# A change to a kernel

A Trainium2 kernel in Tile. Each change is traced through the code before it is run; then its result is given, and at the end why.

## The inputs

From the reference program:

~~~python
D_MODEL = 1024
BATCH = 1
SEQ = 256
DEPTH = 2
GRID_W = 64
CTX_LEN = 256
D_MIX = D_MODEL
F_GROUPS = 4
F_GROUP_DIM = 64
F_WIDTH = F_GROUPS * F_GROUP_DIM
MLA_HEADS = 8
QK_NOPE_DIM = 64
QK_ROPE_DIM = 32
V_HEAD_DIM = 64
MLA_WIDTH = MLA_HEADS * V_HEAD_DIM
Q_LORA_RANK = 256
KV_LORA_RANK = 128
CONV_WIDTH = D_MIX - F_WIDTH - MLA_WIDTH
CONV_KERNEL = 31
D_IN = F_WIDTH + Q_LORA_RANK + KV_LORA_RANK + QK_ROPE_DIM + 2 * CONV_WIDTH
SPLITS = (F_WIDTH,
          F_WIDTH + Q_LORA_RANK,
          F_WIDTH + Q_LORA_RANK + KV_LORA_RANK,
          F_WIDTH + Q_LORA_RANK + KV_LORA_RANK + QK_ROPE_DIM)
D_FF = 4 * D_MODEL
N_MOD = 6
ROPE_BASE = 10000.0
ROPE_AXIS_DIM = QK_ROPE_DIM // 2
ATTN_SCALE = (QK_NOPE_DIM + QK_ROPE_DIM) ** -0.5
Q_BLOCK = 128
EPS = 1e-6
DEPTH_2 = 1
N_BRANCH = 3
MIX_W = D_MODEL // 2
RWKV_HEAD = 64
RWKV_HEADS = MIX_W // RWKV_HEAD
RWKV_DECAY_RANK = 64
RWKV_A_RANK = 64
RWKV_G_RANK = 128
RWKV_GN_EPS = RWKV_HEAD * 1e-5
S5_GROUP = 16
def setup_inputs(seed=0):
    out = dict(first_inputs(seed))
    for name, value in second_inputs(seed + 1).items():
        if name != "x":
            out[name + "_2"] = value
    return out
def setup_inputs(seed=0):
    import zlib
    import numpy as np
    out = dict(_drawn_inputs(seed))
    spreads = {}
    factors = {'norm1_g': 3.886,
     'q_norm_g': 8.0,
     'kv_norm_g': 8.0,
     'b_dw': 8.0,
     'conv_ln_g': 4.95,
     'conv_ln_b': 8.0,
     'norm_mix_2': 3.165,
     'rw_w_up_2': 2.75,
     'rw_a0_2': 5.663,
     'rw_k_k_2': 64.0,
     'rw_k_a_2': 7.025,
     'rw_ln_w_2': 37.313,
     'rw_ln_b_2': 41.993,
     's5_a_re_2': 64.0,
     's5_a_im_2': 38.024,
     's5_b_re_2': 52.368,
     's5_b_im_2': 54.104,
     's5_c_re_2': 54.04,
     's5_c_im_2': 52.2,
     's5_log_step_2': 42.744,
     's5_b_glu_2': 64.0,
     'gla_norm_2': 7.646,
     'norm_mem_2': 8.0,
     'norm_xattn_2': 8.0,
     'norm_ffn_2': 17.091,
     'ffn_conv_b_2': 17.455,
     'norm_final_2': 7.968}
    for name, (base, spread) in spreads.items():
        noise = np.random.default_rng([zlib.crc32(name.encode()), seed]).standard_normal(out[name].shape)
        drawn = base * np.exp(spread * noise) if base else spread * noise
        out[name] = __import__('jax').numpy.asarray(drawn.astype(out[name].dtype))
    for name, factor in factors.items():
        out[name] = (out[name] * factor).astype(out[name].dtype)
    return out
~~~

## The kernel

This version passes the check below. Parts that the changes do not touch are left out, as marked.

~~~python
from contextlib import ExitStack
import numpy as np
import concourse.bacc as bacc
import concourse.bass as bass
import concourse.tile as tile
from concourse import mybir
from concourse.bass_utils import run_bass_kernel_spmd
F32 = mybir.dt.float32
F32R = mybir.dt.float32r
U32 = mybir.dt.uint32
AF = mybir.ActivationFunctionType
ALU = mybir.AluOpType
AX = mybir.AxisListType
PSUM = bass.MemoryType.PSUM
P = 128
T = 256
D = 1024
KD = D // P
HEADS = 8
DECAY = float(np.exp(-0.5))
def pack_w(w, kt, mc):
    m = w.shape[1]
    return np.ascontiguousarray(
        w.reshape(kt, P, m // mc, mc).transpose(2, 1, 0, 3).reshape(m // mc, P, kt * mc)
    )
def cols(v):
    return v.reshape(-1, P).T
def feat(a):
    return a.T.reshape(-1, P, a.shape[0]).transpose(1, 0, 2)
def constants():
# ... lines 31 to 38 left out
    for g in range(2):
        s = slice(g * 64, g * 64 + 64)
        bd[s, 0, s] = np.cos(a64) / 128.0
        bd[s, 1, s] = np.sin(a64) / 128.0
# ... lines 43 to 47 left out
    inv = (10000.0 ** (-np.arange(0, 16, 2, dtype=np.float32) / 16)).astype(np.float32)
    row = (n // 64).astype(np.float32)
    col = (n % 64).astype(np.float32)
    ang = np.concatenate([row[:, None] * inv, col[:, None] * inv], axis=-1).astype(np.float64)
# ... lines 52 to 90 left out
C_OFF, C_ARR, C_LEN = constants()
# ... lines 92 to 117 left out
W_OUT_CHUNK = 256
# ... lines 119 to 187 left out
class Prog:
    def __init__(self, nc, tc, a, voff, es, dump=None):
        self.nc, self.tc, self.a, self.voff, self.es = nc, tc, a, voff, es
        self.n = 0
        self.dump_to = dump
        pool = es.enter_context(tc.tile_pool(name="const", bufs=1))
        self.cp = pool
        self.cst = {"a": pool.tile([P, C_LEN["a"]], F32, name="cst_a")}
        nvec = sum(n for _, n in voff.values())
        self.vec = pool.tile([P, nvec], F32, name="vec")
        self.wp = es.enter_context(tc.tile_pool(name="wp", bufs=1))
        self.ps = es.enter_context(tc.tile_pool(name="ps", bufs=1, space=PSUM))
        self.sm = es.enter_context(tc.tile_pool(name="sm", bufs=8))
        self.x2 = [pool.tile([P, T], F32, name=f"x2_{m}") for m in range(KD)]
    def nm(self, s):
        self.n += 1
        return f"{s}_{self.n}"
    def c(self, name):
        p, o, n = C_OFF[name]
        return self.cst[p][:, o:o + n]
    def load_cst(self, part, pool):
        self.cst[part] = pool.tile([P, C_LEN[part]], F32, name="cst_" + part)
        o = sum(C_LEN[q] for q in C_LEN if q < part)
        self.nc.sync.dma_start(self.cst[part], self.a["cst"][:, o:o + C_LEN[part]])
    def v(self, name):
        o, n = self.voff[name]
        return self.vec[:, o:o + n]
    def eps(self, k):
        return self.c("eps")[:, k:k + 1]
    def mark(self, label):
        pass
    def dump(self, name, ap):
        if self.dump_to is not None and name in self.dump_to:
            self.nc.sync.dma_start(self.a[name], ap)
    def psum(self, tag="mm", bufs=3):
        return self.ps.tile([P, 512], F32, tag=tag, bufs=bufs, name=self.nm(tag))
    RAW, HL = 3, 3
    def raw(self, src, f):
        w = self.wp.tile([P, 2048], F32, tag="raw", bufs=self.RAW, name=self.nm("raw"))
        self.nc.sync.dma_start(w[:, :f], src)
        return w
    def wsplit(self, src, kt, mc):
        nc = self.nc
        w = self.raw(src, kt * mc)
        kh = max(1, 1024 // mc)
        parts = []
        for k0 in range(0, kt, kh):
            s, e = k0 * mc, min(kt, k0 + kh) * mc
            h = self.wp.tile([P, 1024], F32R, tag="wh", bufs=self.HL, name=self.nm("wh"))
            l = self.wp.tile([P, 1024], F32R, tag="wl", bufs=self.HL, name=self.nm("wl"))
            nc.scalar.copy(h[:, :e - s], w[:, s:e])
            nc.vector.tensor_sub(l[:, :e - s], w[:, s:e], h[:, :e - s].bitcast(F32))
            parts.append((h, l))
        def block(k, c, n=P):
            h, l = parts[k // kh]
            o = (k % kh) * mc + c
            return h[:, o:o + n], l[:, o:o + n]
        return block
    def split(self, src, hi, lo):
        self.nc.scalar.copy(hi, src)
        self.nc.vector.tensor_sub(lo, src, hi.bitcast(F32))
    def mm3(self, out, lh, ll, rh, rl, start, stop):
        mm = self.nc.tensor.matmul
        mm(out, lh, rh, start=start, stop=False)
        mm(out, lh, rl, start=False, stop=False)
        mm(out, ll, rh, start=False, stop=stop)
    def linear(self, w, kt, mc, rhs, n, evac, chunks=None, m0=0, lead=False):
        chunks = range(w.shape[0]) if chunks is None else chunks
        m = m0
        for ci in chunks:
            wb = self.wsplit(w[ci], kt, mc)
            if lead and ci == chunks[0]:
                nj = mc // P
                nn = [n(m + j) if callable(n) else n for j in range(nj)]
                pss = [self.psum() for _ in range(nj)]
                for k in range(kt):
                    rh, rl = rhs[k]
                    for j, ps in enumerate(pss):
                        self.mm3(ps[:, :nn[j]], *wb(k, j * P), rh[:, :nn[j]], rl[:, :nn[j]], k == 0, k == kt - 1)
                for ps in pss:
                    evac(m, ps)
                    m += 1
                continue
            for j in range(mc // P):
                nn = n(m) if callable(n) else n
                ps = self.psum()
                for k in range(kt):
                    rh, rl = rhs[k]
                    self.mm3(ps[:, :nn], *wb(k, j * P), rh[:, :nn], rl[:, :nn], k == 0, k == kt - 1)
                evac(m, ps)
                m += 1
    def rstd(self, tiles, n, dim, eps, ones="ones", out=None):
        nc = self.nc
        sqs = []
        for t in tiles:
            sq = self.tmp(n, "sq")
            nc.scalar.activation(sq, t, AF.Square)
            if len(tiles) > 2 and len(sqs) == 1 and t is not tiles[-1]:
                nc.gpsimd.tensor_add(sqs[0], sqs[0], sq)
            else:
                sqs.append(sq)
        ps = self.psum("ax")
        for k, sq in enumerate(sqs):
            nc.tensor.matmul(ps[:, :n], self.c(ones), sq, start=k == 0, stop=k == len(sqs) - 1)
        r = out if out is not None else self.tmp(n, "rstd")
        nc.scalar.activation(r, ps[:, :n], AF.Ln, bias=self.eps(eps), scale=1.0 / dim)
        nc.scalar.activation(r, r, AF.Exp, scale=-0.5)
        return r
    def stt(self, out, in0, s, in1, op0=ALU.mult, op1=ALU.mult):
        self.nc.vector.scalar_tensor_tensor(out, in0, s, in1, op0=op0, op1=op1)
    def tmp(self, n, name="tmp"):
        return self.tp.tile([P, self.NT], F32, tag="tmp", bufs=self.NTMP, name=self.nm(name))[:, :n]
    def hlt(self, n, name="hl"):
        return self.ap.tile([P, 2, n], F32R, tag="hl", bufs=self.NHL, name=self.nm(name))
    def hl(self, n, name="hl"):
        t = self.hlt(n, name)
        return t[:, 0, :], t[:, 1, :]
    def modulation(self, l):
        nc = self.nc
        mod = self.mods[l]
        w = self.a[f"w_mod{l}"]
        for r in range(3):
            self.mark(f"mod{l}")
            ps = self.psum("ax")
            for k in range(KD):
                raw = self.raw(w[r, k], 2048)
                for g in range(4):
                    nc.tensor.matmul(ps[32 * g:32 * g + 32, :], self.cs[:, k, :], raw[:, g * 512:g * 512 + 512],
                                     start=k == 0, stop=k == KD - 1, tile_position=(0, 32 * g))
                if k < KD - 1:
                    yield
                    self.mark(f"mod{l}")
            row = self.tmp(512, "mrow")
            nc.scalar.copy(row, ps)
            pt = self.psum("ax")
            for b in range(4):
                nc.tensor.transpose(pt[:, b * P:b * P + P], row[:, b * P:b * P + P], self.c("ident"))
            bm = self.v(f"b_mod{l}")[:, 16 * r:16 * r + 16].rearrange("p (g b) -> p b g", g=4)
            pv = pt.rearrange("p (b g e) -> p b g e", b=4, g=4)
            for i in range(2):
                nc.vector.tensor_add(
                    mod[:, i, 16 * r:16 * r + 16].rearrange("p (g b) -> p b g", g=4), pv[:, :, :, i], bm)
            yield
    def fill(self, n):
        for _ in range(n):
            while self.filler:
                try:
                    next(self.filler[0])
                    break
                except StopIteration:
                    self.filler.pop(0)
        self.mark("after_fill")
    def scale1(self, mod, chunk, g, name):
        s1 = self.cp.tile([P, 2, KD], F32, name=name)
        for i in range(2):
            self.stt(s1[:, i, :], mod[:, i, 8 * chunk:8 * chunk + 8], 1.0, g, ALU.add, ALU.mult)
        return s1
    def norm_mod(self, mod, s1, shift, streams):
        nc = self.nc
        n = T * len(streams)
        r = self.rstd([t[:, :n] for t in self.x], n, D, 0)
        out = []
        for k in range(KD):
            hi, lo = self.hl(512)
            t = self.tmp(n)
            for i in streams:
                s = slice(i * T, i * T + T)
                sh = mod[:, i, 8 * shift + k:8 * shift + k + 1]
                self.stt(t[:, s], self.x[k][:, s], s1[:, i, k:k + 1], r[:, s])
                nc.scalar.activation(hi[:, s], t[:, s], AF.Identity, bias=sh)
                self.stt(lo[:, s], t[:, s], sh, hi[:, s].bitcast(F32), ALU.add, ALU.subtract)
            out.append((hi, lo))
        return out
    def resid(self, mod, gate, streams):
        def evac(m, ps):
            for i in streams:
                s = slice(i * T, i * T + T)
                self.stt(self.x[m][:, s], ps[:, s], mod[:, i, 8 * gate + m:8 * gate + m + 1], self.x[m][:, s],
                         ALU.mult, ALU.add)
        return evac
    def softmax_T(self, ps, n, scale, ptp, q):
        nc = self.nc
        mx = self.sm.tile([P, 1], F32, tag="mx", name=self.nm("mx"))
        nc.vector.reduce_max(mx, ps[:, :n], axis=AX.X, negate=True)
        mb = self.sm.tile([P, 1], F32, tag="mb", name=self.nm("mb"))
        nc.vector.tensor_scalar_mul(mb, mx, scale)
        p = self.tmp(512, "prob")
        s = self.sm.tile([P, 1], F32, tag="sum", name=self.nm("sum"))
        nc.scalar.activation(p[:, :n], ps[:, :n], AF.Exp, bias=mb, scale=scale, accum_out=s)
        rc = self.sm.tile([P, 1], F32, tag="rc", name=self.nm("rc"))
        nc.vector.reciprocal(rc, s)
        nc.scalar.activation(p[:, :n], p[:, :n], AF.Copy, scale=rc)
        for kt in range(n // P):
            nc.tensor.transpose(ptp(kt)[:, q * P:q * P + P], p[:, kt * P:kt * P + P], self.c("ident"))
    def layer(self, l):
        nc = self.nc
        a = self.a
        last = l == 1
        streams = (0,) if last else (0, 1)
        n = T * len(streams)
        mod = self.mods[l]
        s1 = self.scale1(mod, 1, self.v(f"norm1_g{l}"), f"s1_{l}")
        self.mark(f"L{l}.norm1")
        h = self.norm_mod(mod, s1, 0, (0, 1))
        self.dump(f"h{l}", h[0][0].bitcast(F32))
        self.mark(f"L{l}.in")
# ... lines 394 to 396 left out
        u = [self.tp.tile([P, 2, 286], F32, tag=f"u{j}", name=self.nm("u"), bufs=1) for j in range(2)]
# ... lines 398 to 402 left out
        def rotate(ps):
            tm = self.tmp(T, "rope")
            t2 = self.tmp(T, "rope")
            nc.vector.tensor_mul(tm[64:96, :], ps[96:128, :T], rope[96:128, :])
            nc.vector.tensor_mul(t2[64:96, :], ps[64:96, :T], rope[64:96, :])
            nc.vector.tensor_add(ps[64:96, :T], t2[64:96, :], tm[64:96, :])
        def ev_in(m, ps):
            if m == 0:
                nc.scalar.copy(ckv, ps)
            elif m == 1:
                rotate(ps)
                self.split(ps[64:96, :], kr[64:96, 0, :], kr[64:96, 1, :])
            elif m in (2, 3):
                nc.scalar.copy(cq[m - 2][:, :n], ps[:, :n])
            elif m in (4, 6):
                g = self.tmp(512, "glu")
                nc.scalar.activation(g[:, :n], ps[:, :n], AF.Sigmoid)
                state["g"] = g
            elif m in (5, 7):
                t = u[(m - 5) // 2]
                nc.vector.tensor_mul(t[:, :len(streams), 15:271], ps[:, :n].rearrange("p (s t) -> p s t", t=T),
                                     state["g"][:, :n].rearrange("p (s t) -> p s t", t=T))
            else:
                nc.scalar.copy(zf[m - 8][:, :n], ps[:, :n])
        self.linear(a[f"w_in{l}"], KD, 256, h, lambda m: 512 if m < 2 else n, ev_in, lead=True)
        self.fill(4)
        self.mark(f"L{l}.kv")
        r = self.rstd([ckv], 512, 128, 0)
        t = self.tmp(512)
        ckvn = self.hl(512)
        self.stt(t, ckv, self.v(f"kv_norm_g{l}"), r)
        self.split(t, *ckvn)
        r = self.rstd([c_[:, :n] for c_ in cq], n, 256, 0)
        cqn = []
        for j in range(2):
            t = self.tmp(512)
            self.stt(t[:, :n], cq[j][:, :n], self.v(f"q_norm_g{l}")[:, j:j + 1], r)
            hi, lo = self.hl(512)
            self.split(t[:, :n], hi[:, :n], lo[:, :n])
            cqn.append((hi, lo))
        wkv = self.wsplit(a[f"w_ukv{l}"][0], 1, 1024)
        vt = []
        for tt in range(4):
            ps = self.psum()
            s = slice(tt * P, tt * P + P)
            self.mm3(ps, ckvn[0][:, s], ckvn[1][:, s], *wkv(0, 512, 512), True, True)
            v = self.hl(512)
            self.split(ps, *v)
            vt.append(v)
        self.mark(f"L{l}.fourier")
        ab = []
        for tt in range(n // P):
            ps = self.psum("ax")
            for j in range(2):
                nc.tensor.matmul(ps[:, j * T:j * T + T], zf[j][:, tt * P:tt * P + P], self.c("dft_c"),
                                 start=True, stop=True)
            t = self.tmp(512, "ab")
            nc.scalar.copy(t, ps)
            ab.append(t)
        yf = []
        for j in range(2):
            ps = self.psum("ax")
            for s in range(len(streams)):
                for m in range(2):
                    t = ab[2 * s + m]
                    o = ps[:, s * T:s * T + T]
                    nc.tensor.matmul(o, t[:, j * T:j * T + P], self.c("dft_pc")[:, m * T:m * T + T],
                                     start=m == 0, stop=False)
                    nc.tensor.matmul(o, t[:, j * T + P:j * T + T], self.c("dft_ps")[:, m * T:m * T + T],
                                     start=False, stop=m == 1)
            hi, lo = self.hl(512)
            self.split(ps[:, :n], hi[:, :n], lo[:, :n])
            yf.append((hi, lo))
        cat = [None] * 8
        def to_cat(at):
            def evac(m, ps):
                hi, lo = self.hl(512)
                self.split(ps[:, :n], hi[:, :n], lo[:, :n])
                cat[at + m] = (hi, lo)
            return evac
        self.linear(a[f"w_fourier{l}"], 2, 256, yf, n, to_cat(0))
        self.mark(f"L{l}.attn")
        pair_w = {}
        for pr in range(4):
            if pr % 2 == 0:
                pair_w["q"] = self.wsplit(a[f"w_uq{l}"][pr // 2], 2, 512)
            wq = pair_w["q"]
            qs, ks = [], []
            for e in range(2):
                hd = 2 * pr + e
                ps = self.psum()
                for k in range(2):
                    self.mm3(ps[:, :n], *wq(k, (hd % 4) * P), cqn[k][0][:, :n], cqn[k][1][:, :n], k == 0, k == 1)
                rotate(ps)
                q = self.hlt(512, "q")
                self.split(ps[0:96, :n], q[0:96, 0, :n], q[0:96, 1, :n])
                qs.append(q)
            ps = self.psum()
            self.mm3(ps, *wkv(0, pr * P), ckvn[0], ckvn[1], True, True)
            for e in range(2):
                kt_ = self.hlt(512, "k")
                self.split(ps[64 * e:64 * e + 64, :], kt_[0:64, 0, :], kt_[0:64, 1, :])
                nc.gpsimd.tensor_scalar(kt_[64:96, :, :], kr[64:96, :, :].bitcast(F32), 1.0, None, op0=ALU.mult)
                ks.append(kt_)
            ahi, alo = self.hl(512)
            for e in range(2):
                hd = 2 * pr + e
                q, kk = qs[e], ks[e]
                po = self.psum()
                for si in streams:
                    k0 = 0 if si == 0 else 2
                    nk = 4 - k0
                    pts = [self.psum("ax") for _ in range(nk // 2)]
                    def ptp(kt, pts=pts):
                        return pts[kt // 2][:, (kt % 2) * T:(kt % 2) * T + T]
                    for qt in range(2):
                        sc = self.psum("sc", 2)
                        s = slice(si * T + qt * P, si * T + qt * P + P)
                        self.mm3(sc[:, :nk * P], q[0:96, 0, s], q[0:96, 1, s], kk[0:96, 0, k0 * P:],
                                 kk[0:96, 1, k0 * P:], True, True)
                        self.softmax_T(sc, nk * P, 96.0 ** -0.5, ptp, qt)
                    for b in range(nk // 2):
                        ph, pl = self.hl(512, "pt")
                        self.split(pts[b], ph, pl)
                        for kt in range(2):
                            vh, vl = vt[k0 + 2 * b + kt]
                            s = slice(hd * 64, hd * 64 + 64)
                            f = slice(kt * T, kt * T + T)
                            self.mm3(po[0:64, si * T:si * T + T], vh[:, s], vl[:, s], ph[:, f], pl[:, f],
                                     b == 0 and kt == 0, b == nk // 2 - 1 and kt == 1)
                o = slice(64 * e, 64 * e + 64)
                self.split(po[0:64, :n], ahi[o, :n], alo[o, :n])
            cat[2 + pr] = (ahi, alo)
            self.fill(9)
        self.mark(f"L{l}.conv")
        ns = len(streams)
        acc = []
        for j in range(2):
            w = self.v(f"w_dw{l}")[:, 31 * j:31 * j + 31]
            ac = self.tmp(512, f"acc{j}")
            av = ac[:, :n].rearrange("p (s t) -> p s t", t=T)
            nc.vector.tensor_scalar(av, u[j][:, :ns, 0:T], w[:, 0:1], self.v(f"b_dw{l}")[:, j:j + 1],
                                    op0=ALU.mult, op1=ALU.add)
            for k in range(1, 31):
                self.stt(av, u[j][:, :ns, k:k + T], w[:, k:k + 1], av, ALU.mult, ALU.add)
            acc.append(ac)
        ps = self.psum("ax")
        for j in range(2):
            nc.tensor.matmul(ps[:, :n], self.c("ones"), acc[j][:, :n], start=j == 0, stop=j == 1)
        for j in range(2):
            self.stt(acc[j][:, :n], ps[:, :n], -1.0 / 256, acc[j][:, :n], ALU.mult, ALU.add)
        r = self.rstd([t[:, :n] for t in acc], n, 256, 0)
        cv = []
        for j in range(2):
            self.stt(acc[j][:, :n], acc[j][:, :n], self.v(f"conv_ln_g{l}")[:, j:j + 1], r)
            nc.scalar.activation(acc[j][:, :n], acc[j][:, :n], AF.Silu, bias=self.v(f"conv_ln_b{l}")[:, j:j + 1])
            hi, lo = self.hl(512)
            self.split(acc[j][:, :n], hi[:, :n], lo[:, :n])
            cv.append((hi, lo))
        self.linear(a[f"w_pw2{l}"], 2, 256, cv, n, to_cat(6))
        for k in range(8):
            self.dump(f"cat{l}_{k}", cat[k][0].bitcast(F32))
        self.mark(f"L{l}.wo")
        self.linear(a[f"w_o{l}"], KD, 256, cat, n, self.resid(mod, 2, streams))
        self.mark(f"L{l}.norm2")
        s2 = self.scale1(mod, 4, self.v(f"norm2_g{l}"), f"s2_{l}")
        h = self.norm_mod(mod, s2, 3, streams)
        self.mark(f"L{l}.mlp")
        hid = {}
        def ev_mlp(m, ps):
            t = self.tmp(512)
            nc.scalar.activation(t[:, :n], ps[:, :n], AF.Relu)
            self.stt(t[:, :n], ps[:, :n], 0.0, t[:, :n], ALU.max, ALU.mult)
            hi, lo = self.hl(512)
            self.split(t[:, :n], hi[:, :n], lo[:, :n])
            hid[m] = (hi, lo)
        def up(qd):
            self.linear(a[f"w_mlp1{l}"], KD, 256, h, n, ev_mlp, range(4 * qd, 4 * qd + 4), 8 * qd, lead=qd == 0)
        def down(qd):
            self.linear(a[f"w_mlp2{l}"], KD, 256, [hid[8 * qd + k] for k in range(8)], n,
                        self.resid(mod, 5, streams), range(4 * qd, 4 * qd + 4))
        up(0)
        for qd in range(4):
# ... lines 586 to 588 left out
        for k in range(8):
            self.dump(f"xl{l}_{k}", self.x[k])
    def block1(self):
        nc = self.nc
        a = self.a
        with ExitStack() as es:
            self.NHL, self.NTMP, self.NT = 20, 12, 512
            self.ap = es.enter_context(self.tc.tile_pool(name="a1", bufs=1))
            self.tp = es.enter_context(self.tc.tile_pool(name="t1", bufs=1))
            self.x = [self.ap.tile([P, 2 * T], F32, name=f"x{m}", bufs=1) for m in range(KD)]
            for m in range(KD):
                nc.sync.dma_start(self.x[m], a["xc"][:, m, :])
            self.load_cst("b", self.tp)
            cc = self.v("cc").rearrange("p (k i) -> p k i", i=2)
            self.cs = self.cp.tile([P, KD, 32], F32, name="cs")
            nc.vector.memset(self.cs, 0.0)
            nc.scalar.activation(self.cs[:, :, 0:2], cc, AF.Silu)
            self.mods = [self.cp.tile([P, 2, 48], F32, name=f"mod{l}") for l in range(2)]
            self.filler = [self.modulation(l) for l in range(2)]
            self.fill(8)
            for l in range(2):
                self.layer(l)
            self.mark("final1")
            n = T
            r = self.rstd([t[:, :n] for t in self.x], n, D, 0)
            for k in range(KD):
                self.stt(self.x2[k], self.x[k][:, :n], self.v("final_norm_g")[:, k:k + 1], r)
    def norm2(self, src, g, n=T):
        r = self.rstd(src, n, D, 0)
        out = []
        for k in range(len(src)):
            hi, lo = self.hl(n)
            t = self.tmp(n)
            self.stt(t, src[k], g[:, k:k + 1], r)
            self.split(t, hi, lo)
            out.append((hi, lo))
        return out
    def resid2(self, m, ps):
        self.nc.vector.tensor_add(self.x2[m], ps[:, :T], self.x2[m])
    def rwkv(self, h):
        nc = self.nc
        mm = nc.tensor.matmul
        a = self.a
        cp = self.rp
        A3 = "p (c t) -> p c t"
        def f1(name):
            return cp.tile([P, T], F32, tag="f1", bufs=22, name=self.nm("rw_" + name))
        self.mark("rw.in")
        mu = self.v("rw_mu")
        wup = cp.tile([P, 512], F32, name="rw_up")
        nc.sync.dma_start(wup, a["rw_up"])
        gup = cp.tile([P, 512], F32, name="rw_gup")
        nc.sync.dma_start(gup, a["rw_gup"])
        sh = {}
        def ev(m, ps):
            i = {0: 12, 1: 13}.get(m, m - 2)
            t = f1(f"rw{i}")
            one = self.sm.tile([P, 1], F32, tag="mu1", name=self.nm("mu1"))
            nc.vector.tensor_scalar(one, mu[:, i:i + 1], -1.0, 1.0, op0=ALU.mult, op1=ALU.add)
            nc.scalar.activation(t, ps[:, :T], AF.Copy, scale=one)
            self.stt(t[:, 1:T], ps[:, 0:T - 1], mu[:, i:i + 1], t[:, 1:T], ALU.mult, ALU.add)
            sh[i] = t
        self.linear(a["w2_rw"], KD, 256, h, T, ev)
# ... lines 652 to 658 left out
        E = cp.tile([P, 4, 4, 65], F32, name="rw_E")
        nc.gpsimd.memset(E[:, :, :, 0:1], 1.0)
        AR = [cp.tile([P, 4, 2, 64], F32, name=f"rw_AR{j}") for j in range(4)]
        B, K, G = [], [], []
        bonus = []
        Tk = [cp.tile([P, 2, 512], F32, name=f"rw_tok{q}") for q in range(3)]
        for j in range(4):
# ... lines 666 to 699 left out
            one = self.sm.tile([P, 1], F32, tag="mu1", name=self.nm("ka1"))
# ... lines 701 to 722 left out
        def hp(hd):
            return slice(64 * (hd % 2), 64 * (hd % 2) + 64)
        def cc_(c):
            return slice(64 * (c % 2), 64 * (c % 2) + 64)
        def bc(name, lo=0, n=8):
            return self.c(name)[:, lo:lo + 64].unsqueeze(1).to_broadcast([P, n, 64])
        H3 = "p (h t) -> p h t"
        self.mark("rw.mat")
        U, MG = [], []
        for par in range(2):
            hr = slice(64 * par, 64 * par + 64)
            L = self.tmp(512, "L")
# ... lines 735 to 742 left out
            tms, u0 = cp.tile([P, 512], F32, name=f"rw_T{par}"), cp.tile([P, 512], F32, name=f"rw_U{par}")
# ... lines 744 to 747 left out
            gm, hm, m_ = (cp.tile([P, 8, 64], F32, name=f"rw_{q}{par}") for q in ("gm", "hm", "mm"))
# ... lines 749 to 766 left out
                def prod(lhs, rhs):
                    p_ = self.psum("ax")
                    for q in range(8):
                        for cc in range(2):
                            f = slice(q * 64, q * 64 + 64)
                            mm(p_[cc_(cc), f], lhs[cc_(cc), f], rhs[cc_(cc), f], start=True, stop=True)
                    return p_
# ... lines 774 to 785 left out
        Sp = [cp.tile([P, 4, 2, 64], F32, name=f"rw_S{q}") for q in range(2)]
        for q in range(2):
            nc.gpsimd.memset(Sp[q], 0.0)
        Y = [f1(f"y{j}") for j in range(4)]
# ... lines 790 to 853 left out
    def s5_tables(self):
        nc = self.nc
        cp = self.rp
        V = nc.vector
        def t16(name):
            return cp.tile([P, 16], F32, name="s5_" + name)
# ... lines 860 to 862 left out
        tmp = t16("tmp")
# ... lines 864 to 898 left out
        back = cp.tile([P, 2, 16, 64], F32, name="s5_back")
        fwd = cp.tile([P, 2, 16, 64], F32, name="s5_fwd")
# ... lines 901 to 904 left out
        pr, pi = t16("pr0"), t16("pi0")
# ... lines 906 to 929 left out
    def s5(self, u, tabs):
        nc = self.nc
        V = nc.vector
        cp = self.rp
# ... lines 934 to 937 left out
        for n in ("re", "im"):
            t = cp.tile([P, 4, P], F32, name=f"s5_b{n}")
            nc.sync.dma_start(t, self.a[f"s5_b_{n}"])
            bw.append(t)
            t = cp.tile([P, 16, 32], F32, name=f"s5_c{n}")
            nc.sync.dma_start(t, self.a[f"s5_c_{n}"])
            cw.append(t)
        cn = cp.tile([P, 16, 32], F32, name="s5_cimn")
        nc.gpsimd.tensor_scalar(cn, cw[1], -1.0, None, op0=ALU.mult)
        out = []
        for jj in range(4):
            z = cp.tile([P, 2, 4, T], F32, tag="s5_z", bufs=1, name=self.nm("s5_z"))
# ... lines 950 to 966 left out
            for c in range(4):
# ... lines 968 to 974 left out
                if c < 3:
                    init = self.sm.tile([P, 2, 4], F32, tag="s5i", name=self.nm("s5i"))
                    tm = self.sm.tile([P, 2, 4], F32, tag="s5it", name=self.nm("s5it"))
# ... lines 978 to 1001 left out
            y = cp.tile([P, T], F32, name=f"s5_y{jj}")
# ... lines 1003 to 1012 left out
        def ev(m, ps):
            g = self.tmp(T)
            nc.scalar.activation(g, ps[:, :T], AF.Sigmoid, bias=self.v("s5_b_glu")[:, m:m + 1])
            V.tensor_mul(g, g, out[m])
            self.dump(f"y_s5{m}", g)
            hi, lo = self.hl(T)
            self.split(g, hi, lo)
            res[m] = (hi, lo)
        self.linear(self.a["w2_glu"], 4, 512, ys, T, ev)
        return res
    def gla(self, h):
        nc = self.nc
        V = nc.vector
        mm = nc.tensor.matmul
        a = self.a
        cp = self.rp
        self.mark("gla.in")
        gku = cp.tile([P, T], F32, name="gk_up")
        nc.sync.dma_start(gku, a["gk_up"])
        gkd = cp.tile([P, T], F32, name="gla_gkd")
        qk = [cp.tile([P, T], F32, name=f"gla_qk{m}") for m in range(4)]
        go = [cp.tile([P, T], F32, name=f"gla_go{m}") for m in range(4)]
# ... lines 1035 to 1044 left out
        vt = []
        for tau in range(2):
            t = cp.tile([P, 512], F32, name=f"gla_v{tau}")
# ... lines 1048 to 1064 left out
        cs = cp.tile([P, 2, 4, 64], F32, name="gla_cs")
# ... lines 1066 to 1068 left out
        eb = cp.tile([P, 2, 4, 64], F32, name="gla_eb")
# ... lines 1070 to 1078 left out
        for i in range(2):
            t = cp.tile([P, T], F32, name=f"gla_qd{i}")
            self.stt(t, qk[i], 0.125, eb[:, i].rearrange("p c t -> p (c t)"))
            qd.append(t)
            t = cp.tile([P, T], F32, name=f"gla_ki{i}")
# ... lines 1084 to 1088 left out
        pt = self.psum("ax")
# ... lines 1090 to 1093 left out
        kt = cp.tile([P, 2, T], F32, name="gla_kt")
        nc.scalar.copy(kt, pt.rearrange("p (a b) -> p a b", a=2))
        def hp(hd):
            return slice(64 * (hd % 2), 64 * (hd % 2) + 64)
        def cc_(c):
            return slice(64 * (c % 2), 64 * (c % 2) + 64)
        self.mark("gla.core")
        at = cp.tile([P, 2, 4, P], F32, name="gla_att")
# ... lines 1102 to 1116 left out
        S = [None]
        for c in range(3):
# ... lines 1119 to 1123 left out
            Sn = cp.tile([P, 4, P], F32, name=f"gla_S{c}")
# ... lines 1125 to 1133 left out
        for hd in range(4):
# ... lines 1135 to 1153 left out
    def mixer2(self):
        nc = self.nc
        a = self.a
        with ExitStack() as es:
            self.mark("b2.norm")
            h = self.norm2(self.x2, self.v("norm_mix"))
            self.load_cst("c", self.tp)
            with self.tc.tile_pool(name="rw", bufs=1) as self.rp:
                y_rw = self.rwkv(h)
            mgp = es.enter_context(self.tc.tile_pool(name="mgp", bufs=1))
            merged = [mgp.tile([P, T], F32, name=f"mg{m}") for m in range(KD)]
            def merge(b, y, first):
                self.mark(f"merge{b}")
                gt = {}
                def evg(m, ps):
                    t = mgp.tile([P, T], F32, tag="gate", bufs=4, name=self.nm("gate"))
                    nc.scalar.activation(t, ps[:, :T], AF.Sigmoid)
                    gt[m] = t
                def evb(m, ps):
                    if first:
                        nc.vector.tensor_mul(merged[m], ps[:, :T], gt[m])
                    else:
                        nc.vector.tensor_mul(gt[m], ps[:, :T], gt[m])
                        nc.vector.tensor_add(merged[m], merged[m], gt[m])
                for q in range(2):
                    self.linear(a["w2_gate"], KD, 256, h, T, evg, range(4 * b + 2 * q, 4 * b + 2 * q + 2), 4 * q)
                    self.linear(a["w2_br"], 4, 512, y, T, evb, range(2 * b + q, 2 * b + q + 1), 4 * q)
            merge(0, y_rw, True)
            with self.tc.tile_pool(name="gl", bufs=1) as self.rp:
                y_gla = self.gla(h)
            merge(2, y_gla, False)
            self.rp = es.enter_context(self.tc.tile_pool(name="s5", bufs=1))
            tabs = self.s5_tables()
            self.mark("s5.in")
            u = [self.rp.tile([P, T], F32, name=f"s5_u{m}") for m in range(4)]
            self.linear(a["w2_s5"], KD, 256, h, T, lambda m, ps: nc.scalar.copy(u[m], ps[:, :T]))
            merge(1, self.s5(u, tabs), False)
            self.mark("b2.out")
            ms = []
            for m in range(KD):
                hi, lo = self.hl(T)
                self.split(merged[m], hi, lo)
                ms.append((hi, lo))
            self.linear(a["w2_out"], KD, 256, ms, T, self.resid2)
            for k in range(8):
                self.dump(f"x2a_{k}", self.x2[k])
    def xattn(self):
# ... lines 1201 to 1203 left out
        mem = self.tp.tile([P, KD, T], F32, name="mem", bufs=1)
# ... lines 1205 to 1207 left out
        def evk(m, ps):
            kT[m] = self.hl(T)
            self.split(ps[:, :T], *kT[m])
        self.linear(a["wk"], KD, 256, mn, T, evk)
        vt = [[None] * 4 for _ in range(2)]
# ... lines 1213 to 1229 left out
        def evq(m, ps):
            qT[m] = self.hl(T)
            self.split(ps[:, :T], *qT[m])
# ... lines 1233 to 1235 left out
        for hd in range(4):
            pts = self.psum("ax")
            for qt in range(2):
                sc = self.psum("sc", 2)
                s = slice(qt * P, qt * P + P)
                for k in range(2):
                    q, kk = qT[2 * hd + k], kT[2 * hd + k]
                    self.mm3(sc[:, :T], q[0][:, s], q[1][:, s], kk[0], kk[1], k == 0, k == 1)
                self.softmax_T(sc, T, 256.0 ** -0.5, lambda kt: pts[:, kt * T:kt * T + T], qt)
            pt = []
            for kt in range(2):
                t = self.hl(T)
                self.split(pts[:, kt * T:kt * T + T], *t)
                pt.append(t)
            for dt in range(2):
                po = self.psum()
                for kt in range(2):
                    v = vt[kt][hd]
                    s = slice(dt * P, dt * P + P)
                    self.mm3(po[:, :T], v[0][:, s], v[1][:, s], *pt[kt], kt == 0, kt == 1)
                t = self.hl(T)
                self.split(po[:, :T], *t)
                oT.append(t)
        self.mark("xa.wo")
        self.linear(a["wo"], KD, 256, oT, T, self.resid2)
        for k in range(8):
            self.dump(f"x2b_{k}", self.x2[k])
    def ffn(self):
        nc = self.nc
        a = self.a
        self.mark("ffn.norm")
        h = self.norm2(self.x2, self.v("norm_ffn"))
        cw = self.v("ffn_conv").rearrange("p (m k) -> p m k", k=3)
        hid = [None] * 22
        st = {}
        def ev(m, ps):
            i = (m % 2) * 22 + m // 2
            t = self.tmp(T, "fu")
            nc.scalar.activation(t, ps[:, :T], AF.Identity, scale=cw[:, i, 2:3], bias=self.v("ffn_conv_b")[:, i:i + 1])
            self.stt(t[:, 1:], ps[:, 0:T - 1], cw[:, i, 1:2], t[:, 1:], ALU.mult, ALU.add)
            self.stt(t[:, 2:], ps[:, 0:T - 2], cw[:, i, 0:1], t[:, 2:], ALU.mult, ALU.add)
            if m % 2 == 0:
                nc.scalar.activation(t, t, AF.Silu)
                st["g"] = t
            else:
                nc.vector.tensor_mul(t, t, st["g"])
                hid[m // 2] = self.hl(T)
                self.split(t, *hid[m // 2])
        self.mark("ffn.up")
        self.linear(a["w_up"], KD, 256, h, T, ev)
        self.mark("ffn.down")
        for q in range(2):
            self.linear(a["w_down"], 11, 128, hid[11 * q:11 * q + 11], T, self.resid2, range(8 * q, 8 * q + 8))
    def block2(self):
        with ExitStack() as es:
            self.NHL, self.NTMP, self.NT = 20, 8, 512
            with self.tc.tile_pool(name="a2", bufs=1) as self.ap, self.tc.tile_pool(name="t2", bufs=1) as self.tp:
                self.mixer2()
            self.NHL, self.NTMP = 36, 10
            self.ap = es.enter_context(self.tc.tile_pool(name="a3", bufs=1))
            self.tp = es.enter_context(self.tc.tile_pool(name="t3", bufs=1))
            self.xattn()
            self.ffn()
            self.mark("final2")
            r = self.rstd(self.x2, T, D, 0)
            for k in range(KD):
                self.stt(self.x2[k], self.x2[k], self.v("norm_final")[:, k:k + 1], r)
    def load(self):
        nc = self.nc
        nc.sync.dma_start(self.vec, self.a["vec"])
        self.load_cst("a", self.cp)
def program(nc, tc, a, out, voff, parts=("1", "2"), dump=None):
    with ExitStack() as es:
        g = Prog(nc, tc, a, voff, es, dump)
        g.load()
        if "1" in parts:
            g.block1()
        else:
            for m in range(KD):
                nc.sync.dma_start(g.x2[m], a["xc"][:, m, :T])
        if "2" in parts:
            g.block2()
        for m in range(KD):
            nc.sync.dma_start(out[:, m, :], g.x2[m])
def kernel(**inputs):
    i = {k: np.asarray(v) for k, v in inputs.items()}
# ... lines 1322 to 1324 left out
    for k, v in arrays.items():
        aps[k] = nc.dram_tensor(k, v.shape, F32, kind="ExternalInput").ap()
    out = nc.dram_tensor("out_0_dram", (P, KD, T), F32, kind="ExternalOutput").ap()
    with tile.TileContext(nc) as tc:
        program(nc, tc, aps, out, voff)
    r = run_bass_kernel_spmd(nc, [arrays], core_ids=[0])
# ... lines 1331 to 1333 left out
~~~

## The check

Each version is built for the chip and then run in the instruction-level simulator with its race detector on. The run must end, and the outputs must be finite and agree with the reference within bounds. A version can fail by a data race, a semaphore race, a deadlock, NaN or inf, wrong values, a read of memory that it has not written, or a refusal by the build. The simulator fills memory that was never written with NaN and refuses most reads of bytes that still belong to an earlier tile. Tile gives a tile its slot at its first write; tiles of one tag take their slots in the order in which the code first writes them, while other ready work may be reordered; a deadlock over slots is found when the kernel is built.

## Change 1, to the kernel above

~~~diff
--- before.py
+++ after.py
@@ -1,4 +1,4 @@
-from contextlib import ExitStack
+from contextlib import ExitStack, contextmanager
 import numpy as np
 import concourse.bacc as bacc
 import concourse.bass as bass
@@ -198,7 +198,6 @@
         self.wp = es.enter_context(tc.tile_pool(name="wp", bufs=1))
         self.ps = es.enter_context(tc.tile_pool(name="ps", bufs=1, space=PSUM))
         self.sm = es.enter_context(tc.tile_pool(name="sm", bufs=8))
-        self.x2 = [pool.tile([P, T], F32, name=f"x2_{m}") for m in range(KD)]
     def nm(self, s):
         self.n += 1
         return f"{s}_{self.n}"
@@ -214,8 +213,15 @@
         return self.vec[:, o:o + n]
     def eps(self, k):
         return self.c("eps")[:, k:k + 1]
+    phase = ""
     def mark(self, label):
-        pass
+        self.phase = label
+    @contextmanager
+    def temps(self, name, nhl, ntmp, nt):
+        self.NHL, self.NTMP, self.NT = nhl, ntmp, nt
+        with self.tc.tile_pool(name="a" + name, bufs=1, reuse_waits="tile") as self.ap:
+            with self.tc.tile_pool(name="t" + name, bufs=1, reuse_waits="tile") as self.tp:
+                yield
     def dump(self, name, ap):
         if self.dump_to is not None and name in self.dump_to:
             self.nc.sync.dma_start(self.a[name], ap)
@@ -317,7 +323,7 @@
                 if k < KD - 1:
                     yield
                     self.mark(f"mod{l}")
-            row = self.tmp(512, "mrow")
+            row = self.cp.tile([P, 512], F32, tag="mrow", name=self.nm("mrow"))
             nc.scalar.copy(row, ps)
             pt = self.psum("ax")
             for b in range(4):
@@ -329,6 +335,7 @@
                     mod[:, i, 16 * r:16 * r + 16].rearrange("p (g b) -> p b g", g=4), pv[:, :, :, i], bm)
             yield
     def fill(self, n):
+        ph = self.phase
         for _ in range(n):
             while self.filler:
                 try:
@@ -336,7 +343,7 @@
                     break
                 except StopIteration:
                     self.filler.pop(0)
-        self.mark("after_fill")
+        self.mark(ph)
     def scale1(self, mod, chunk, g, name):
         s1 = self.cp.tile([P, 2, KD], F32, name=name)
         for i in range(2):
@@ -380,6 +387,12 @@
         for kt in range(n // P):
             nc.tensor.transpose(ptp(kt)[:, q * P:q * P + P], p[:, kt * P:kt * P + P], self.c("ident"))
     def layer(self, l):
+        with self.temps(f"m{l}", 15, 24, 512):
+            self.load_cst("b", self.tp)
+            self.mixer(l)
+        with self.temps(f"f{l}", 24, 8, 512):
+            self.mlp(l)
+    def mixer(self, l):
         nc = self.nc
         a = self.a
         last = l == 1
@@ -446,8 +459,8 @@
             ps = self.psum()
             s = slice(tt * P, tt * P + P)
             self.mm3(ps, ckvn[0][:, s], ckvn[1][:, s], *wkv(0, 512, 512), True, True)
-            v = self.hl(512)
-            self.split(ps, *v)
+            v = self.tmp(512, "v")
+            nc.scalar.copy(v, ps)
             vt.append(v)
         self.mark(f"L{l}.fourier")
         ab = []
@@ -482,6 +495,23 @@
             return evac
         self.linear(a[f"w_fourier{l}"], 2, 256, yf, n, to_cat(0))
         self.mark(f"L{l}.attn")
+        ns = len(streams)
+        acc = [self.tmp(512, f"acc{j}") for j in range(2)]
+        def taps():
+            for j in range(2):
+                w = self.v(f"w_dw{l}")[:, 31 * j:31 * j + 31]
+                av = acc[j][:, :n].rearrange("p (s t) -> p s t", t=T)
+                nc.vector.tensor_scalar(av, u[j][:, :ns, 0:T], w[:, 0:1], self.v(f"b_dw{l}")[:, j:j + 1],
+                                        op0=ALU.mult, op1=ALU.add)
+                yield 1
+                for k in range(1, 31):
+                    self.stt(av, u[j][:, :ns, k:k + T], w[:, k:k + 1], av, ALU.mult, ALU.add)
+                    yield 1
+        tap = taps()
+        def conv(k):
+            for _ in range(k):
+                if next(tap, 0) == 0:
+                    break
         pair_w = {}
         for pr in range(4):
             if pr % 2 == 0:
@@ -504,14 +534,13 @@
                 self.split(ps[64 * e:64 * e + 64, :], kt_[0:64, 0, :], kt_[0:64, 1, :])
                 nc.gpsimd.tensor_scalar(kt_[64:96, :, :], kr[64:96, :, :].bitcast(F32), 1.0, None, op0=ALU.mult)
                 ks.append(kt_)
-            ahi, alo = self.hl(512)
-            for e in range(2):
-                hd = 2 * pr + e
-                q, kk = qs[e], ks[e]
-                po = self.psum()
-                for si in streams:
-                    k0 = 0 if si == 0 else 2
-                    nk = 4 - k0
+            po = self.psum()
+            for si in streams:
+                k0 = 0 if si == 0 else 2
+                nk = 4 - k0
+                pt = []
+                for e in range(2):
+                    q, kk = qs[e], ks[e]
                     pts = [self.psum("ax") for _ in range(nk // 2)]
                     def ptp(kt, pts=pts):
                         return pts[kt // 2][:, (kt % 2) * T:(kt % 2) * T + T]
@@ -521,31 +550,25 @@
                         self.mm3(sc[:, :nk * P], q[0:96, 0, s], q[0:96, 1, s], kk[0:96, 0, k0 * P:],
                                  kk[0:96, 1, k0 * P:], True, True)
                         self.softmax_T(sc, nk * P, 96.0 ** -0.5, ptp, qt)
+                    pt.append([])
                     for b in range(nk // 2):
-                        ph, pl = self.hl(512, "pt")
-                        self.split(pts[b], ph, pl)
-                        for kt in range(2):
-                            vh, vl = vt[k0 + 2 * b + kt]
-                            s = slice(hd * 64, hd * 64 + 64)
-                            f = slice(kt * T, kt * T + T)
-                            self.mm3(po[0:64, si * T:si * T + T], vh[:, s], vl[:, s], ph[:, f], pl[:, f],
-                                     b == 0 and kt == 0, b == nk // 2 - 1 and kt == 1)
-                o = slice(64 * e, 64 * e + 64)
-                self.split(po[0:64, :n], ahi[o, :n], alo[o, :n])
-            cat[2 + pr] = (ahi, alo)
-            self.fill(9)
+                        t = self.tmp(512, "pt")
+                        nc.scalar.copy(t, pts[b])
+                        pt[e].append(t)
+                for kt in range(nk):
+                    f = slice(kt % 2 * T, kt % 2 * T + T)
+                    for e in range(2):
+                        hd = 2 * pr + e
+                        nc.tensor.matmul(po[64 * e:64 * e + 64, si * T:si * T + T], vt[k0 + kt][:, hd * 64:hd * 64 + 64],
+                                         pt[e][kt // 2][:, f], start=kt == 0, stop=kt == nk - 1,
+                                         tile_position=(0, 64 * e))
+                conv(4)
+                self.fill(4 if last else 2)
+            hi, lo = self.hl(512)
+            self.split(po[:, :n], hi[:, :n], lo[:, :n])
+            cat[2 + pr] = (hi, lo)
         self.mark(f"L{l}.conv")
-        ns = len(streams)
-        acc = []
-        for j in range(2):
-            w = self.v(f"w_dw{l}")[:, 31 * j:31 * j + 31]
-            ac = self.tmp(512, f"acc{j}")
-            av = ac[:, :n].rearrange("p (s t) -> p s t", t=T)
-            nc.vector.tensor_scalar(av, u[j][:, :ns, 0:T], w[:, 0:1], self.v(f"b_dw{l}")[:, j:j + 1],
-                                    op0=ALU.mult, op1=ALU.add)
-            for k in range(1, 31):
-                self.stt(av, u[j][:, :ns, k:k + T], w[:, k:k + 1], av, ALU.mult, ALU.add)
-            acc.append(ac)
+        conv(99)
         ps = self.psum("ax")
         for j in range(2):
             nc.tensor.matmul(ps[:, :n], self.c("ones"), acc[j][:, :n], start=j == 0, stop=j == 1)
@@ -564,6 +587,12 @@
             self.dump(f"cat{l}_{k}", cat[k][0].bitcast(F32))
         self.mark(f"L{l}.wo")
         self.linear(a[f"w_o{l}"], KD, 256, cat, n, self.resid(mod, 2, streams))
+    def mlp(self, l):
+        nc = self.nc
+        a = self.a
+        mod = self.mods[l]
+        streams = (0,) if l == 1 else (0, 1)
+        n = T * len(streams)
         self.mark(f"L{l}.norm2")
         s2 = self.scale1(mod, 4, self.v(f"norm2_g{l}"), f"s2_{l}")
         h = self.norm_mod(mod, s2, 3, streams)
@@ -592,13 +621,10 @@
         nc = self.nc
         a = self.a
         with ExitStack() as es:
-            self.NHL, self.NTMP, self.NT = 20, 12, 512
-            self.ap = es.enter_context(self.tc.tile_pool(name="a1", bufs=1))
-            self.tp = es.enter_context(self.tc.tile_pool(name="t1", bufs=1))
-            self.x = [self.ap.tile([P, 2 * T], F32, name=f"x{m}", bufs=1) for m in range(KD)]
+            xp = es.enter_context(self.tc.tile_pool(name="x1", bufs=1, side="right"))
+            self.x = [xp.tile([P, 2 * T], F32, name=f"x{m}") for m in range(KD)]
             for m in range(KD):
                 nc.sync.dma_start(self.x[m], a["xc"][:, m, :])
-            self.load_cst("b", self.tp)
             cc = self.v("cc").rearrange("p (k i) -> p k i", i=2)
             self.cs = self.cp.tile([P, KD, 32], F32, name="cs")
             nc.vector.memset(self.cs, 0.0)
@@ -609,10 +635,12 @@
             for l in range(2):
                 self.layer(l)
             self.mark("final1")
-            n = T
-            r = self.rstd([t[:, :n] for t in self.x], n, D, 0)
-            for k in range(KD):
-                self.stt(self.x2[k], self.x[k][:, :n], self.v("final_norm_g")[:, k:k + 1], r)
+            self.x2p = self.es.enter_context(self.tc.tile_pool(name="x2", bufs=1, reuse_waits="tile"))
+            self.x2 = [self.x2p.tile([P, T], F32, name=f"x2_{m}") for m in range(KD)]
+            with self.temps("fin", 1, 6, 256):
+                r = self.rstd([t[:, :T] for t in self.x], T, D, 0)
+                for k in range(KD):
+                    self.stt(self.x2[k], self.x[k][:, :T], self.v("final_norm_g")[:, k:k + 1], r)
     def norm2(self, src, g, n=T):
         r = self.rstd(src, n, D, 0)
         out = []
@@ -1288,12 +1316,9 @@
             self.linear(a["w_down"], 11, 128, hid[11 * q:11 * q + 11], T, self.resid2, range(8 * q, 8 * q + 8))
     def block2(self):
         with ExitStack() as es:
-            self.NHL, self.NTMP, self.NT = 20, 8, 512
-            with self.tc.tile_pool(name="a2", bufs=1) as self.ap, self.tc.tile_pool(name="t2", bufs=1) as self.tp:
+            with self.temps("mix", 20, 8, 512):
                 self.mixer2()
-            self.NHL, self.NTMP = 36, 10
-            self.ap = es.enter_context(self.tc.tile_pool(name="a3", bufs=1))
-            self.tp = es.enter_context(self.tc.tile_pool(name="t3", bufs=1))
+            es.enter_context(self.temps("xa", 36, 10, 512))
             self.xattn()
             self.ffn()
             self.mark("final2")
@@ -1311,6 +1336,8 @@
         if "1" in parts:
             g.block1()
         else:
+            g.x2p = es.enter_context(tc.tile_pool(name="x2", bufs=1))
+            g.x2 = [g.x2p.tile([P, T], F32, name=f"x2_{m}") for m in range(KD)]
             for m in range(KD):
                 nc.sync.dma_start(g.x2[m], a["xc"][:, m, :T])
         if "2" in parts:
~~~

### Trace

1. The hunks in order.
 - Import of `contextmanager`.
 - `x2` tiles leave the const pool; they are made in `block1` or in `program`.
 - `mark` stores a phase; `temps` opens pools `a…`/`t…` with `reuse_waits="tile"` and sets NHL, NTMP, NT.
 - `modulation`: `row` moves from tag `tmp` to tag `mrow` in `cp`, one buffer.
 - `fill` restores the phase.
 - `layer` becomes `mixer` in `temps(m, 15, 24)` plus `mlp` in `temps(f, 24, 8)`; constant part "b" is loaded per layer.
 - `vt` becomes single F32 `tmp` tiles.
 - Conv taps become a generator, stepped from the attention loop; `acc` is allocated before attention.
 - Attention order becomes si, then e; plain F32 PV matmuls at `tile_position=(0, 64 * e)`; `self.fill(9)` per pair becomes `self.fill(4 if last else 2)` per pair and stream.
 - `block1`: x in pool `x1` on the right side, x2 in pool `x2`, pools `fin`.
 - `block2` and `program` use the new pools.

2. `x2`: is any use left without a definition? `block1` makes `self.x2` before the final `stt`; the other branch makes it before its DMA. `block2` and the output DMA come after. Every reader has a writer, so this closes.

3. `row` in `cp`: `nc.scalar.copy(row, ps)` writes all 512 columns and four transposes read them. Six passes share one slot, each released after its transposes. Moving it was necessary: `self.fill(8)` in `block1` now runs before any `self.tp` exists. `raw`, `psum` and `c("ident")` need only `wp`, `ps` and the constants. Is "ident" in part "a"? The layout is left out, but `softmax_T` in `xattn` uses ident after pool `t1`, holder of "b", has closed in the passing code. So it is not in "b", and the first fill has it.

4. How many filler steps run, now that the attention call has changed? In `modulation`, each r yields for k = 0..6 (`if k < KD - 1: yield`), 7 yields, then once after the `tensor_add` into `mod`. That is 8 steps per r and 24 per layer. `fill` makes one successful `next` per count; a StopIteration pops and goes on without costing a count. The two generators need 48 steps.
 Old count by the end of layer 0's attention: 8 (`block1`) + 4 (`self.fill(4)`) + 4 × 9 = 48. Everything, `mods[1]` included, was complete before layer 1 began.

5. New count, layer 0. After `block1`: 8, so `mods[0]` columns 0..15 are written, which norm1 needs (chunks 0 and 1). After `self.fill(4)`: 12. In attention, pr = 0 adds 2 + 2 for two streams: 16, so r = 1 is done. pr = 1: 20. pr = 2: 24, `mods[0]` complete. pr = 3: 28. For layer 0 itself: `resid(mod, 2)` reads columns 16..23, `scale1(mod, 4)` reads 32..39, gate 5 reads 40..47; all are written by step 24, before w_o. Layer 0 is served.

6. New count, layer 1. At 28 the second generator has made 4 steps: k = 0..3 of r = 0, accumulated in a PSUM tile only. Its first `tensor_add` into `mods[1]` is its step 8, total 32. Layer 1's `mixer` starts with `s1 = self.scale1(mod, 1, ...)`, which runs `self.stt(s1[:, i, :], mod[:, i, 8 * chunk:8 * chunk + 8], ...)` on columns 8..15 of `mods[1]`, then `norm_mod`, which reads columns 0..7 as `sh`. The next printed fill, `self.fill(4)`, comes after the in-linear and would only then bring the total to 32. Four steps are missing at the first read.

7. Does anything else advance the filler between? Lines 586 to 588 of the MLP loop and 394 to 402 are partly left out. The MLP loop has three hidden lines, and it must call `down(qd)` and a guarded `up` for the next qd, since only `up(0)` stands outside. The old sum was exactly 48 without any hidden fill, and the new sum is 28 + 4 + 4 × 4 = 48 over both layers, again with none. Lines 394 to 402 of layer 1 come after `norm_mod`, too late; in layer 0 they would break the exact 48 only harmlessly, but nothing printed points to a fill there. On the printed lines no write of `mods[1]` precedes the read.

8. What does such a read meet? `self.mods` are tiles of `cp`, and no memset touches them. The read comes before the first write in code order, so Tile records no producer for it; the tile has not had its slot by then. The bytes are unwritten for columns 0..15. That is a read of memory never written. If the run were allowed to go on, NaN would spread through `s1` into `h`.

9. Remaining places. PV matmuls: output rows 64e..64e+63, two quadrants for each e, one bank. The Trainium skill's PSUM page says `first_mm` clears the whole bank on the quadrants written. The two e groups interleave in different quadrants, so neither clears the other. For si = 1, the `start` clears bits of the finished si = 0 columns but not their data; no later matmul adds there. Contraction: `vt[...]` has 128 tokens on partitions and `pt` has 128 keys on partitions; shapes [128,64] and [128,256] fit.

10. hl slots, NHL 15: norm_mod holds 8. At pr = 3 the live ones are kr 1, ckvn 1, cqn 2, cat 0..1, cat 2..4, q 2, k 2, new 1 = 14. Fits. In the MLP, h 8 plus at most two hid groups of 8 = 24 equals NHL 24. tmp in attention: vt 4, acc 2, pt 4, prob and rope a few, under 24.

11. Conv generator: 62 yields; 8 × 4 = 32 in layer 0 and 16 in layer 1, with `conv(99)` finishing the rest before `ones` is applied. `u` was filled by `ev_in`. `n`, `T`, `ns` are in scope. The split halves of `block1` pools nest: `fin` closes before x1 leaves. Whether `reuse_waits` and `side` are accepted cannot be read here. A space total cannot be formed, because the constant lengths are left out.

12. Weighing: the fill shortage holds on every schedule, as it is fixed by trace order, 28 steps against 32. Only a hidden fill inside three lines would undo it. The forecast is that the version fails with a read of the unwritten `mods[1]` in layer 1's `scale1`; a build refusal over the new pools or NaN reported first is less likely.

Verdict before the run: it reads memory that it has not written, or goes out of bounds (chance of passing: 9 in 100).

### Result

The version read memory that it had not written, or went out of bounds.

~~~text
RuntimeError: Attempt to read data for sbuf tensor mod1_95 (id: 18) accessed memory that's uninitialized
~~~

## Trying a fix

Steps 4 to 6 found this fault. The message's `mod1_95` is `self.mods[1]`, read by layer 1's `scale1` at filler step 28, four short of step 32. A repair must supply four steps in layer 0; three per stream there give 8 + 4 + 8 × 3 = 36.

~~~diff
--- before.py
+++ after.py
@@ -564,5 +564,5 @@
                                          tile_position=(0, 64 * e))
                 conv(4)
-                self.fill(4 if last else 2)
+                self.fill(4 if last else 3)
             hi, lo = self.hl(512)
             self.split(po[:, :n], hi[:, :n], lo[:, :n])
~~~

At 36 steps, columns 0 to 15 of `mods[1]` are written before layer 1's norm. Layer 1 adds 4 and 16, so the second generator finishes in pr = 1, before w_o. One `ax` bank stays held across yields, as at 28 steps, leaving two for `pts`. The remaining risk is a fault hidden so far: the column-tiled PV matmuls, which this run is not known to have reached. Chance of passing: 82 in 100.

The patched version passed the check.

The run confirms that 36 steps suffice in the simulator; no chip ran it. The patch cures the fault. It gives up the even spread: the filler ends in pr = 1 of layer 1, leaving later fills empty. "must supply four steps in layer 0" is too strict: a longer first fill, or one before layer 1's norm, would do. The message names only the tile; that `scale1` is its first reader is read from the printed code.

## Why change 1 failed

The rule comes from the code and the message: a value must be written in trace order before its reader, so what counts is the number of steps made by the first read, not the total. The old `self.fill(9)` per pair protected these reads by finishing both generators within layer 0. A chip would be harmed (not run): `h` would be built from whatever those bytes hold.

The trace in hindsight. The trace reached the cause: step 6 decided it, on the counts of steps 4 and 5, which recount. Step 7 rested on left-out lines and inferred that they hold no fill; the failure confirms that no write came in time. Step 12's "Only a hidden fill inside three lines would undo it" is too narrow: a fill in the left-out lines 394 to 402 would run in layer 0 too, before layer 1's first read. Step 10's slot counts also lean on left-out lines, those that make `kr` and those of the MLP loop, though the patched version met no deadlock there. The doubt over `reuse_waits` and `side` in step 11 is settled: the build took them.

To carry over. When a change alters how often or where a generator-driven producer is stepped, count its steps up to the first reader of each result, against the yield at which that result is written, rather than comparing only the grand total.
